# A change to a kernel

A Trainium2 kernel in raw Bass. Each change is traced through the code before it is run; then its result is given, and at the end why.

## The inputs

From the reference program:

~~~python
D_MODEL = 1024
BATCH = 1
SEQ = 256
DEPTH = 1
FOURIER_GROUPS = 4
FOURIER_GROUP_DIM = 128
D_FOURIER = FOURIER_GROUPS * FOURIER_GROUP_DIM
D_CONV = D_MODEL
CONV_WIDTH = 3
N_BRANCHES = 2
D_IN_PROJ = D_FOURIER + 3 * D_CONV + N_BRANCHES * D_MODEL
N_EXPERTS = 16
EC_CAPACITY = 2
D_EXPERT = 2048
N_MOD = 6
RMS_EPS = 1e-6
HEAD_DIM = 64
NSA_HEADS = 8
NSA_KV_GROUPS = 2
NSA_HPG = NSA_HEADS // NSA_KV_GROUPS
NSA_WIDTH = NSA_HEADS * HEAD_DIM
NSA_KV_WIDTH = NSA_KV_GROUPS * HEAD_DIM
CMP_LEN = 32
CMP_STRIDE = 16
CMP_HIDDEN = 2 * HEAD_DIM
SLC_BLOCK = 64
SLC_TOPN = 16
WINDOW = 512
MOBA_HEADS = 8
MOBA_WIDTH = MOBA_HEADS * HEAD_DIM
MOBA_BLOCK = 256
MOBA_TOPK = 3
TOTAL_HEADS = NSA_HEADS + MOBA_HEADS
Q_CHUNK = 32
COL_WIDTHS = (NSA_WIDTH, 6 * NSA_KV_WIDTH, 3 * NSA_HEADS, NSA_WIDTH, 3 * MOBA_WIDTH, MOBA_WIDTH, 2 * D_MODEL)
IN_COLS = NSA_WIDTH + 6 * NSA_KV_WIDTH + 3 * NSA_HEADS + NSA_WIDTH + 3 * MOBA_WIDTH + MOBA_WIDTH + 2 * D_MODEL
DEPTH_3 = 2
def setup_inputs(seed=0):
    out = dict(first_inputs(seed))
    for name, value in second_inputs(seed + 1).items():
        if name != "x":
            out[name + "_2"] = value
    for name, value in third_inputs(seed + 2).items():
        if name != "x":
            out[name + "_3"] = value
    return out
def setup_inputs(seed=0):
    import zlib
    import numpy as np
    out = dict(_drawn_inputs(seed))
    spreads = {}
    factors = {'g_norm_mix': 3.807,
     'b_gate': 8.0,
     'g_norm_moe': 5.534,
     'b_router': 8.0,
     'cmp_pe_k_2': 8.0,
     'na_rpb_3': 6.211,
     'diff_lambda_3': 6.296,
     'diff_subln_3': 2.78,
     'mla_q_norm_3': 8.0,
     'mla_kv_norm_3': 8.0}
    for name, (base, spread) in spreads.items():
        noise = np.random.default_rng([zlib.crc32(name.encode()), seed]).standard_normal(out[name].shape)
        drawn = base * np.exp(spread * noise) if base else spread * noise
        out[name] = __import__('jax').numpy.asarray(drawn.astype(out[name].dtype))
    for name, factor in factors.items():
        out[name] = (out[name] * factor).astype(out[name].dtype)
    return out
~~~

## The kernel

This version passes the check below. Parts that the changes do not touch are left out, as marked.

~~~python
import math
from contextlib import ExitStack
import numpy as np
import concourse.bass as bass
from concourse import mybir
ALU = mybir.AluOpType
ACT = mybir.ActivationFunctionType
AX_X = mybir.AxisListType.X
F32 = mybir.dt.float32
F32R = mybir.dt.float32r
P = 128
T = 256
TT = T // P
D = 1024
KT = D // P
EPS = 1e-6
NE = 16
CAP = 2 * T // NE
FE = 2048
# ... lines 20 to 25 stand in the diff
NCMP = (T - 32) // 16 + 1
DFF = ((8 * D + 3 * 256 - 1) // (3 * 256)) * 256
FT = DFF // P
LAYERS = 2
ARENA = 21640
GATE_UNITS = (4, 5, 10, 11)
NDIL = ((128, 1), (512, 4), (2048, 16))
GRID_W, NA_ROWS, NA_COLS = 64, 8, 16
NA_SPAN = T // GRID_W
REL = 2 * T
NAREL = 2 * GRID_W
def t5_bucket(rel):
    nb, exact = 16, 8
    side = np.where(rel > 0, nb, 0)
    n = np.abs(rel)
    q = np.maximum(n, 1).astype(np.float32) / np.float32(exact)
    large = exact + (np.log(q) / np.float32(math.log(1024 / exact)) * np.float32(nb - exact)).astype(np.int32)
    return side + np.where(n < exact, n, np.minimum(large, nb - 1))
def build_constants():
    c = {}
    tok = np.arange(T)
    c["ident"] = np.eye(P)
    c["ones"] = np.ones((P, P))
    q, k = tok[:, None], tok[None, :]
    causal = np.where(q >= k, (q - k).astype(np.float64), BIG)
    c["dist"] = np.concatenate([causal[:P, :P], causal[P:, :]], axis=1)
    end = np.arange(16) * 16 + 31
# ... lines 53 to 65 left out
    c["fold"] = (np.arange(P)[:, None] % 32 == np.arange(NE)[None, :]).astype(np.float64)
# ... lines 67 to 74 left out
    at, pos = {}, 0
    for n in names:
        at[n] = (pos, c[n].shape[1])
# ... lines 78 to 83 left out
    return kept, at, dft, np.concatenate([hot, add], axis=1).astype(np.float32)
# ... lines 85 to 99 left out
PIECES = ([f"ada{u}" for u in ADA_FIRST] + names("n1_", 4) + names("uf", 2) + names("dfta", 4) + names("dftb", 2)
          + with_ada(names("v", 4) + names("b", 4) + names("c", 4) + names("ga", 4) + names("gb", 4))
          + names("wf", 4) + names("wc", 4) + names("wo", 4) + names("n2_", 4)
          + ["rt", "lg", "pt", "pm"]
# ... lines 104 to 111 left out
assert len(AT) == len(PIECES)
LAT = {n: i for i, n in enumerate(LP)}
LPN = len(LP)
assert LPN % 4 == 0
UNITS = [f"ada{u}" for u in ADA_FIRST] + ["win0"]
# ... lines 117 to 122 left out
N_MOE = len(UNITS)
UPE = 12
# ... lines 125 to 129 left out
assert len(L3) % RING == 0
# ... lines 131 to 195 left out
assert len(CH3) % 2 == 0
# ... lines 197 to 204 left out
def with_splits(plan, chunks, after):
    last = {c[7]: i for i, c in enumerate(chunks)}
    own = [item[1] for item in plan if item[0] == "piece" and item[1] in last]
    full = []
    for item in plan:
        full.append(item)
        if item[0] == "part" and item[1] in own[1:]:
            n, r, count = item[1:]
            if r == 0:
                full.append(("split", (last[n] + 1, 0)))
            if r == min(1, count - 1):
                full.append(("split", (last[n] + 1, 1)))
        if item == ("job", after):
            full += [("split", (last[own[-1]] + 2, i)) for i in range(2)]
    return full
PLAN2 = with_splits(PLAN2, CH2, None)
PLAN3 = with_splits(PLAN3, CH3, 34)
WOVEN3 = PLAN3.index(("part", "qb0", 0, 8))
def program(nc, a, cst_at, out):
    with ExitStack() as ctx:
        def sb(name, cols, parts=P):
            return ctx.enter_context(nc.sbuf_tensor(name, [parts, cols], F32))[:, :]
        def sem(name):
            return ctx.enter_context(nc.semaphore(name))
        def dram(name, shape):
            return nc.dram_tensor(name, shape, F32, kind="Internal").ap()
        def twice(name, cols):
            with nc.sbuf_tensor(name, [P, cols], F32) as t:
                t = t[:, :]
# ... lines 234 to 240 stand in the diff
        stat = sb("stat", 512)
        mt2 = sb("mt2", 2 * 512)
        arena, arena_r = twice("arena", ARENA)
        psum = ctx.enter_context(nc.psum_tensor("psum", [P, 8, 512], F32))[:, :, :]
        def K(name):
            o, n = cst_at[name]
            return cst[:, o:o + n]
        def R(at, kt, c=2):
            return arena_r[:, at:at + c * kt * T].rearrange("p (c k t) -> p c k t", c=c, k=kt)
        ident, ones = K("ident"), K("ones")
        class Place:
            def __init__(self, at):
                self.at = at
            def __call__(self, n):
                self.at += n
                assert self.at <= ARENA, self.at
                return arena[:, self.at - n:self.at]
        pl = Place(0)
        gate_m, gate_f, gbc = pl(D), pl(D), pl(D)
        base1 = pl.at
        uf = pl(TT * 512).rearrange("p (t n) -> p t n", t=TT)
        v_at = pl.at
        vT = pl(KT * T).rearrange("p (k t) -> p k t", k=KT)
        cv = pl(KT * (T + 2)).rearrange("p (k t) -> p k t", k=KT)
        b_at = pl.at
        bT = pl(KT * T).rearrange("p (k t) -> p k t", k=KT)
        convH, convL = R(v_at, KT, 1)[:, 0], R(b_at, KT, 1)[:, 0]
        ga_at = pl.at
        gaT = pl(KT * T).rearrange("p (k t) -> p k t", k=KT)
        gbT = pl(KT * T).rearrange("p (k t) -> p k t", k=KT)
        Bcs = gbT.rearrange("p (g h) t -> p g (h t)", g=4)
        fmR = R(pl.at, 4)
        pl(2 * 4 * T)
        dfts = pl(TT * 2 * T).rearrange("p (k n) -> p k n", k=TT)
        dftg = pl(2 * P).rearrange("p (c n) -> p c n", c=2)
        vrow = pl(2 * P).rearrange("p (c n) -> p c n", c=2)
        t5tab = pl(8)
        t5vec = pl(REL)
# ... lines 279 to 286 stand in the diff
        lamprod = early(LAYERS * 2 * 32).rearrange("p (l c n) -> p l c n", l=LAYERS, c=2)
        assert early.at <= ga_at + KT * T
        xn1 = vT.rearrange("p k t -> p (k t)").rearrange("p (t d) -> p t d", t=TT)
        mtmp = uf.rearrange("p t n -> p (t n)")
        pm = Place(base1)
        xn2 = pm(TT * D).rearrange("p (t d) -> p t d", t=TT)
        xTm = pm(KT * T).rearrange("p (k t) -> p k t", k=KT)
        acc = pm(TT * D).rearrange("p (t d) -> p t d", t=TT)
        sel = pm(TT * CAP).rearrange("p (t c) -> p t c", t=TT)
        rep = pm(TT * P).rearrange("p (t n) -> p t n", t=TT)
        selT = pm(T)
# ... lines 298 to 317 stand in the diff
        qaT = p2(4 * T).rearrange("p (k t) -> p k t", k=4)
        yR = R(3 * D, KT)
        k2 = p2(2 * 2 * T).rearrange("p (c g t) -> p c g t", c=2, g=2)
        kb2 = p2(2 * 16 * 32).rearrange("p (c l n) -> p c l n", c=2, l=16)
        hk = p2(64).rearrange("p (c n) -> p c n", c=2)
        vcn = p2(2 * HD).rearrange("p (g n) -> p g n", g=2)
        vs = p2(TT * P).rearrange("p (t n) -> p t n", t=TT)
        vw = p2(TT * P).rearrange("p (t n) -> p t n", t=TT)
        gn = p2(TT * 24).rearrange("p (t n) -> p t n", t=TT)
        qbT = p2(4 * T).rearrange("p (k t) -> p k t", k=4)
        vbn = p2(TT * 512).rearrange("p (t n) -> p t n", t=TT)
        zB = p2(TT * 512).rearrange("p (t n) -> p t n", t=TT)
        oA = p2(TT * 512).rearrange("p (t n) -> p t n", t=TT)
        oB = p2(TT * 512).rearrange("p (t n) -> p t n", t=TT)
        mAT = p2(KT * T).rearrange("p (k t) -> p k t", k=KT)
        mBT = p2(KT * T).rearrange("p (k t) -> p k t", k=KT)
        xn3 = mAT.rearrange("p k t -> p (k t)").rearrange("p (t d) -> p t d", t=TT)
        mixn = mBT.rearrange("p k t -> p (k t)").rearrange("p (t d) -> p t d", t=TT)
        ksP = arena[:, 0:4 * T].rearrange("p (f g t) -> p f g t", f=2, g=2)
        kwP = p2(4 * T).rearrange("p (f g t) -> p f g t", f=2, g=2)
        kbP = p2(8 * T).rearrange("p (m f t) -> p m f t", m=4, f=2)
        kcP = p2(64).rearrange("p (f n) -> p f n", f=2)
        yjunk = arena[:, 3 * D:5 * D].rearrange("p (t d) -> p t d", t=TT)
        pj = Place(p2.at)
        sbuf = pj(4 * T).rearrange("p (b n) -> p b n", b=4)
        pbuf = pj(2 * T).rearrange("p (b n) -> p b n", b=2)
        p3 = Place(0)
        nab = p3(8 * T).rearrange("p (h t n) -> p h t n", h=4, t=TT)
        p3.at = 3 * D
        q3 = p3(4 * T).rearrange("p (k t) -> p k t", k=4)
        kdP = p3(8 * T).rearrange("p (m f c t) -> p m f c t", m=2, f=2, c=2)
        knP = arena[:, 2 * D:3 * D].rearrange("p (m f t) -> p m f t", m=2, f=2)
# ... lines 350 to 367 left out
        assert p3.at <= act_end
        p3.at = act_end
        t5b = p3(8 * TT * T).rearrange("p (h t n) -> p h t n", h=8, t=TT)
        pj.at = p3.at
        sbuf3 = pj(4 * T).rearrange("p (b n) -> p b n", b=4)
        qmT = pj(4 * T).rearrange("p (k t) -> p k t", k=4)
        kmT = pj(4 * T).rearrange("p (k t) -> p k t", k=4)
        silu = [sbuf3[:, 2 * b:2 * b + 2, :].rearrange("p b n -> p (b n)") for b in range(2)]
        def small(n, _p=[0]):
            _p[0] += n
            assert _p[0] <= 512
            return stat[:, _p[0] - n:_p[0]]
        neghalf = small(2)
        mod = small(48)
        Am, Bm, Af = small(8), small(8), small(8)
        ssq, rstd = small(2), small(2)
        ssq4 = small(8)
        rsum, rrec = small(2), small(2)
        negmax = small(2)
        jmin, jsum, jrec = small(4), small(4), small(4)
        lamneg = small(LAYERS)
        lamsum = small(4)
        lamexp = small(4)
        subg = small(LAYERS * HD).rearrange("p (l n) -> p l n", l=LAYERS)
        hstat = small(16)
        hrstd = small(8)
        halfs = small(8)
        subl = small(HD)
        spare = small(NJ3)
        t5_row = dram("t5_row", (8, REL))
        t5_rep = dram("t5_rep", (8, (P + 1) * REL))
        na_row = dram("na_row", (LAYERS * 4 * 7, NAREL))
# ... lines 400 to 405 stand in the diff
        e_unit = sem("e_unit")
        w3_ready = [sem(f"w3_ready{i}") for i in range(RING)]
        g_ready = sem("g_ready")
        g_free = [sem(f"g_free{i}") for i in range(4)]
        in_x, in_cst, in_vec, in_b1 = sem("in_x"), sem("in_cst"), sem("in_vec"), sem("in_b1")
        in_moe = sem("in_moe")
        consts_set = sem("consts_set")
        n_sq, n_ms, n_rstd, n_xn = sem("n_sq"), sem("n_ms"), sem("n_rstd"), sem("n_xn")
        v_used = sem("v_used")
        v_cols = sem("v_cols")
        c_act = sem("c_act")
        mod_mm = sem("mod_mm")
        mod_done = sem("mod_done")
        conv_done = sem("conv_done")
        z_done = sem("z_done")
        x1_done = sem("x1_done")
        r_lg, r_exp, r_prob, r_sel = sem("r_lg"), sem("r_exp"), sem("r_prob"), sem("r_sel")
        e_rep, e_gath, e_xe, e_selTp, e_selT = (sem(n) for n in ("e_rep", "e_gath", "e_xe", "e_selTp", "e_selT"))
        e_sel, e_xg, e_xeTp = sem("e_sel"), sem("e_xg"), sem("e_xeTp")
        x1_sq, x1_red = sem("x1_sq"), sem("x1_red")
        e_sil, e_gu, e_hTp, e_hT = (sem(n) for n in ("e_sil", "e_gu", "e_hTp", "e_hT"))
        e_y, e_sc, e_acc = (sem(n) for n in ("e_y", "e_sc", "e_acc"))
        x2_done, x3_done = sem("x2_done"), sem("x3_done")
        g3_ready = sem("g3_ready")
        g3_free = [sem(f"g3_free{i}") for i in range(4)]
        w3_dn = sem("w3_dn")
# ... lines 432 to 436 left out
        pad2_set, pad3_set = sem("pad2_set"), sem("pad3_set")
        in_t5, in_na, in_fin, in_lam = sem("in_t5"), sem("in_na"), sem("in_fin"), sem("in_lam")
        in_rel, rel_st, rel_rep, rel_na = sem("in_rel"), sem("rel_st"), sem("rel_rep"), sem("rel_na")
        lam_s, lam_e = sem("lam_s"), sem("lam_e")
        y_out = sem("y_out")
        merge_done = sem("merge_done")
        act_done = sem("act_done")
        k_s, k_min, k_exp, k_t, k_p, k_o, k_done = (sem(n) for n in ("k_s", "k_min", "k_exp", "k_t", "k_p", "k_o", "k_done"))
        in_post = sem("in_post")
        kb_done, gn_done, m_done, y_done, x4_done = (sem(n) for n in ("kb_done", "gn_done", "m_done", "y_done", "x4_done"))
        j_s, j_min, j_exp, j_t, j_p, j_o, j_done = (sem(n) for n in ("j_s", "j_min", "j_exp", "j_t", "j_p", "j_o", "j_done"))
        s_out = sem("s_out")
        rel_src = sem("rel_src")
        def slot(n, m=RING):
            return ring[:, (n % m) * SLOT:(n % m + 1) * SLOT]
        def chunk(blk, c):
            _, n, kt, width, c0, cols, at, _ = (CH1, CH2, CH3)[blk][c]
            lo = (n % RING) * SLOT + at
            w, low = (t[:, lo:lo + kt * width].rearrange("p (k c) -> p k c", k=kt)[:, :, c0:c0 + cols]
                      for t in (ring, ring_r))
            h0 = RING * SLOT + (c % 2) * 2048
            high = ring_r[:, h0:h0 + kt * cols].rearrange("p (k c) -> p k c", k=kt)
            return w, high, low
        PARTS2 = {U2AT["kvwg"]: 4, U2AT["w1"]: 2, U2AT["ab0"]: 2, U2AT["ab1"]: 2}
        def landed(n):
            return 16 * (n // RING + 1)
        def landed2(n):
            return 16 * sum(PARTS2.get(m, 1) for m in range(n % RING, n + 1, RING))
# ... lines 465 to 470 stand in the diff
            else:
                eng.wait_ge(g3_ready, l * LPN + (i + 1))
        def bank_free(eng, i, l=None):
            if i >= 4:
                if l is None:
                    eng.wait_ge(g_free[i % 4], i // 4)
                else:
                    eng.wait_ge(g3_free[i % 4], l * (LPN // 4) + i // 4)
        def taken(eng, *idx, l=None):
            for i in sorted({i % 4: i for i in sorted(idx)}.values()):
                if l is None:
                    eng.wait_ge(g_free[i % 4], i // 4 + 1)
                else:
                    eng.wait_ge(g3_free[i % 4], l * (LPN // 4) + (i // 4 + 1))
        def G(i):
            return psum[:, i % 4, :]
        def halves(blk, c):
            kt = (CH1, CH2, CH3)[blk][c][2]
            return (slice(0, kt // 2), slice(kt // 2, kt))
        def piece_used(eng, blk, c, l=None):
            name = (CH1, CH2, CH3)[blk][c][7]
            if blk < 2:
                piece(eng, AT[name])
            elif name[:2] == "dn":
                eng.wait_ge(w3_dn, l * 10 + (int(name[2:]) + 1))
            else:
# ... lines 497 to 508 left out
        class High(Splitter):
            def split(self, c, i):
                blk, l = self.blk, self.l
                n = (CH1, CH2, CH3)[blk][c][1]
                if i == 0:
                    if blk == 0:
                        self.eng.wait_ge(w_ready[n % RING], landed(n))
                    elif blk == 1:
                        self.eng.wait_ge(w2_ready[n % RING], landed2(n))
                    else:
                        self.eng.wait_ge(w3_ready[n % RING], landed3(n, l))
# ... lines 520 to 524 left out
        class Low(Splitter):
            def split(self, c, i):
                blk, l = self.blk, self.l
                w, high, low = chunk(blk, c)
                base = 0 if l is None else l * (2 * len(CH3))
# ... lines 530 to 566 left out
        block = ctx.enter_context(nc.Block())
        @block.sync
        def _(sp):
            sp.dma_start(cst, a["c_kept"]).then_inc(in_cst, 16)
            def unit(n, *moves):
                if n >= RING:
                    sp.wait_ge(g_ready, LAST[n - RING] + 1)
                for dst, src in moves:
                    sp.dma_start(dst, src).then_inc(w_ready[n % RING], 16)
            def cols(w, c0, n, kt=KT):
                return w.rearrange("l (k p) n -> p (l k) n", p=P)[:, 0:kt, c0:c0 + n]
            def dst(n, kt, c, at=0):
                return slot(n)[:, at:at + kt * c].rearrange("p (k c) -> p k c", k=kt)
# ... lines 580 to 582 left out
            def win(i):
                n = UAT[f"win{i}"]
                unit(n, (dst(n, KT, 512), cols(a["w_in"], 512 * i, 512)))
            for u in ADA_FIRST:
                ada(u)
                if u == ADA_FIRST[1]:
                    sp.dma_start(x, a["x"].rearrange("b (t p) d -> p (b t) d", p=P)).then_inc(in_x, 16)
            for i in range(11):
                win(i)
                if i == 0:
                    sp.dma_start(gate_m, a["b_ada"][:, 2 * D:3 * D].partition_broadcast(P).squeeze(1)).then_inc(in_b1, 16)
                    sp.dma_start(gate_f, a["b_ada"][:, 5 * D:6 * D].partition_broadcast(P).squeeze(1)).then_inc(in_b1, 16)
                    sp.dma_start(dfts, a["c_dft"][:, 0:TT * 2 * T].rearrange("p (k n) -> p k n", k=TT)).then_inc(in_b1, 16)
                    sp.dma_start(dftg, a["c_dft"][:, TT * 2 * T:].rearrange("p (k n) -> p k n", k=2)).then_inc(in_b1, 16)
                    sp.wait_ge(consts_set, 6)
                    sp.dma_start(wr[:, :, 0:NE], a["w_router"].rearrange("l (k p) e -> p (l k) e", p=P)).then_inc(in_moe, 16)
                    sp.dma_start(brow, a["b_router"].partition_broadcast(P).squeeze(1)).then_inc(in_moe, 16)
                    sp.dma_start(gbc, a["g_final"].unsqueeze(0).partition_broadcast(P).squeeze(1)).then_inc(in_moe, 16)
                if UNITS[UAT[f"win{i}"] + 1][:3] == "ada":
                    ada(int(UNITS[UAT[f"win{i}"] + 1][3:]))
            for i in range(2):
                n = UAT[f"wf{i}"]
                unit(n, (dst(n, 4, 512), cols(a["w_fourier"], 512 * i, 512, 4)))
            for nm, w in (("wc", "w_conv_out"), ("wo", "w_o")):
                for i in range(2):
                    n = UAT[f"{nm}{i}"]
                    unit(n, (dst(n, KT, 512), cols(a[w], 512 * i, 512)))
# ... lines 610 to 642 stand in the diff
                    sp.dma_start(d, src).then_inc(w2_ready[n % RING], 16)
            def w2cols(name, c0, n):
                unit2(name, (dst(U2AT[name], KT, n), cols(a["w_in_2"], c0, n)))
            w2cols("qa", 0, 512)
            w2cols("kv", 512, 512)
            n = U2AT["kvwg"]
            unit2("kvwg", (dst(n, KT, 280), cols(a["w_in_2"], 1024, 280)),
                  (dst(n, 1, HD, KT * 280), cols(a["cmp_w2_k_2"], 0, HD, 1)),
                  (dst(n, 1, HD, KT * 280 + HD), cols(a["cmp_w2_k_2"], 0, HD, 1)),
                  (dst(n, 1, HD, KT * 280 + P), cols(a["cmp_w2_v_2"], 0, HD, 1)))
            n = U2AT["w1"]
            unit2("w1", *[(dst(n, 16, P, 2048 * i), a[f"cmp_w1_{c}_2"].rearrange("o (l c) d e -> (c d) (o l) e", c=2))
                          for i, c in enumerate("kv")])
            for nm, c0 in (("za", 1304), ("qb", 1816), ("kb", 2328), ("vb", 2840), ("zb", 3352), ("mg0", 3864),
                           ("mg1", 4376), ("mg2", 4888), ("mg3", 5400)):
                w2cols(nm, c0, 512)
            for i in range(2):
                n = U2AT[f"ab{i}"]
                unit2(f"ab{i}", (dst(n, 4, 512), cols(a["w_branch_a_2"], 512 * i, 512, 4)),
                      (dst(n, 4, 512, 2048), cols(a["w_branch_b_2"], 512 * i, 512, 4)))
            for i in range(2):
                n = U2AT[f"wo2_{i}"]
                unit2(f"wo2_{i}", (dst(n, KT, 512), cols(a["w_o_2"], 512 * i, 512)))
            for l in range(LAYERS):
                def unit3(name, *moves):
                    n = L3AT[name]
                    if n < RING and l == 0:
                        prev = max(m for m in LAST2 if m % RING == n)
                        sp.wait_ge(g_ready, LAST2[prev] + 1)
                    else:
                        m, ll = (n - RING, l) if n >= RING else (n + len(L3) - RING, l - 1)
                        if m in LAST3:
                            sp.wait_ge(g3_ready, ll * LPN + LAST3[m] + 1)
                        else:
                            sp.wait_ge(w3_dn, ll * 10 + 2 * (m - L3AT["dn0"]) + 2)
                    for d, src in moves:
                        sp.dma_start(d, src).then_inc(w3_ready[n % RING], 16)
                def dst3(n, kt, c, at=0):
                    return slot(n)[:, at:at + kt * c].rearrange("p (k c) -> p k c", k=kt)
# ... lines 682 to 691 left out
                if l == 0:
                    sp.wait_ge(x4_done, 1)
                    sp.wait_ge(rel_rep, 16)
                    for h in range(8):
                        for t in range(TT):
                            o = T - 1 - t * P
                            src = t5_rep[h, o:o + P * (REL - 1)].rearrange("(q w) -> q w", w=REL - 1)[:, 0:T]
                            sp.dma_start(t5b[:, h, t, :], src).then_inc(in_t5, 16)
# ... lines 700 to 710 left out
            sp.wait_ge(y_out, 2)
            sp.dma_start(out.rearrange("b (t p) d -> p (b t) d", p=P), x).then_inc(s_out, 16)
            sp.wait_ge(s_out, 16)
        @block.gpsimd
        def _(pool):
# ... lines 716 to 720 left out
            nc.gpsimd.memset(wr.rearrange("p k e -> p (k e)"), 0.0).then_inc(consts_set, 1)
            def rstd_of(k):
                if k == 1:
                    pool.wait_ge(x1_red, 1)
                else:
                    pool.wait_ge(n_sq, 2 * k + 2 if k == 0 else 2 * k)
                nc.gpsimd.tensor_scalar(rstd, ssq, 1.0 / D, EPS, ALU.mult, ALU.add).then_inc(n_ms, 1)
                pool.wait_ge(n_ms, k + 1)
                if k == 0:
                    pool.wait_ge(consts_set, 1)
                nc.gpsimd.tensor_tensor(rstd, rstd, neghalf, ALU.pow).then_inc(n_rstd, 1)
            rstd_of(0)
            pool.wait_ge(consts_set, 4)
            for l in range(LAYERS):
                for h in range(4):
                    r = (l * 4 + h) * 7
                    pool.dma_start(narow[r:r + 7, 48:79], a["na_rpb_3"][l, h, 4:11, :]).then_inc(rel_na, 16)
            pool.wait_ge(rel_na, 16 * 8)
            pool.dma_start(na_row, narow[0:56, :]).then_inc(rel_na, 16)
            pool.wait_ge(rel_src, 1)
            pool.dma_start(t5_row, t5vec[0:8, :]).then_inc(rel_st, 16)
            pool.wait_ge(rel_na, 16 * 9)
            pool.dma_start(na_rep.rearrange("r (q n) -> r q n", q=GRID_W),
                           na_row.unsqueeze(1).broadcast_to([56, GRID_W, NAREL])).then_inc(rel_na, 16)
            pool.wait_ge(rel_st, 16)
            pool.dma_start(t5_rep[:, 0:P * REL].rearrange("r (q n) -> r q n", q=P),
                           t5_row.unsqueeze(1).broadcast_to([8, P, REL])).then_inc(rel_rep, 16)
            pool.wait_ge(rel_na, 16 * 10)
            rstd_of(1)
            pool.wait_ge(n_xn, 2)
            nc.gpsimd.memset(acc.rearrange("p t d -> p (t d)"), 0.0).then_inc(e_acc, 1)
            pool.wait_ge(e_sel, 1)
            for pad in (arena[:, 0:4 * T], kwP.rearrange("p f g t -> p (f g t)"), kbP.rearrange("p m f t -> p (m f t)"),
                        kcP.rearrange("p f n -> p (f n)")):
                nc.gpsimd.memset(pad, 0.0).then_inc(pad2_set, 1)
            rstd_of(2)
            pool.wait_ge(x3_done, TT)
            pool.dma_start(gbc, a["norm_post_2"].partition_broadcast(P).squeeze(1)).then_inc(in_post, 16)
            rstd_of(3)
            def bias_loads(l):
                for h in range(4):
                    for t in range(TT):
                        for r in range(2):
                            row = l * 28 + (h * 7 + 3 - 2 * t - r)
                            src = na_rep[row:row + 4, GRID_W - 1:GRID_W - 1 + GRID_W * (NAREL - 1)]
                            src = src.rearrange("r (q w) -> q r w", w=NAREL - 1)[:, :, 0:GRID_W]
                            pool.dma_start(nab[GRID_W * r:GRID_W * r + GRID_W, h, t, :].rearrange("p (r n) -> p r n", r=4),
                                           src).then_inc(in_na, 16)
            pool.wait_ge(y_done, 1)
            bias_loads(0)
            rstd_of(4)
            def roots(dst_, src, widths, sq, ms, need, at):
                pool.wait_ge(sq, need)
                for lo, hi, w in widths:
                    o = nc.gpsimd.tensor_scalar(dst_[:, lo:hi], src[:, lo:hi], 1.0 / w, EPS, ALU.mult, ALU.add)
                    o.then_inc(ms, 1)
                pool.wait_ge(ms, at)
                n = widths[-1][1]
                return nc.gpsimd.tensor_tensor(dst_[:, 0:n], dst_[:, 0:n], halfs[:, 0:n], ALU.pow)
            for l in range(LAYERS):
                roots(rstd, ssq, [(0, 2, D)], n3_sq, n3_ms, l * 4 + 2, l * 2 + 1).then_inc(n3_rstd, 1)
                pool.wait_ge(n3_xn, l * 2 + 1)
                if l == 0:
                    nc.gpsimd.memset(arena[:, 2 * D:3 * D], 0.0).then_inc(pad3_set, 1)
# ... lines 785 to 794 left out
        def _(act):
            def squares(xn, src=x, sq=n_sq, done=None):
                for t in range(TT):
                    if done is not None:
# ... lines 799 to 802 left out
            for r0, n, t in ((48, 8, a["g_norm_mix"]), (56, 8, a["g_norm_moe"]), (64, 8, a["c"]),
                             (88, 8, None), (96, 16, a["b_gate"])):
                if t is not None:
# ... lines 806 to 892 left out
            for t in range(TT):
                nc.scalar.activation(ex[:, t, :], lg[:, t, :], ACT.Exp, bias=negmax[:, t:t + 1],
                                     accum_out=rsum[:, t:t + 1]).then_inc(r_exp, 1)
            with act.Fori(0, NE) as e:
                act.wait_ge(e_gath, e + 1)
                nc.scalar.copy(xg, psum[:, 3, 0:T]).then_inc(e_xg, 1)
                act.wait_ge(e_unit, e * UPE + 4)
# ... lines 900 to 902 left out
                act.wait_ge(e_unit, e * UPE + UPE)
# ... lines 904 to 910 left out
            def take(name, d, func=ACT.Copy, scale=1.0, src=None, l=None):
                i = AT[name] if l is None else LAT[name]
                piece(act, i, l)
                src = G(i) if src is None else src(G(i))
                free = g_free if l is None else g3_free
                return nc.scalar.activation(d, src, func, scale=scale).then_inc(free[i % 4], 1)
# ... lines 917 to 1000 left out
            with act.Fori(0, LAYERS) as l:
# ... lines 1002 to 1005 left out
                for kind, n, *_ in PLAN3:
# ... lines 1007 to 1019 left out
                    elif n in KP:
# ... lines 1021 to 1023 left out
                        for lo, rows, d in KP[n]:
                            o = nc.scalar.copy(d[lo:lo + rows], two(G(i)[lo:lo + rows, :]))
# ... lines 1026 to 1073 left out
        def _(pe):
            def mm(o, l, r, s=True, e=True):
                return nc.tensor.matmul(o, l, r, start=s, stop=e)
            def unit(n):
                pe.wait_ge(w_ready[n % RING], landed(n))
            def ready(o, l):
                return o.then_inc(g_ready if l is None else g3_ready, 1)
# ... lines 1081 to 1087 left out
            def split_ready(blk, name, l):
                c = (C1AT, C2AT, C3AT)[blk][name]
                pe.wait_ge(c_low[blk], (0 if l is None else l * (2 * len(CH3))) + 2 * (c + 1))
                return chunk(blk, c)[1:]
            def product(o, lhs, rhs, first, last):
# ... lines 1093 to 1095 left out
                return mm(o, ll, rh, False, last)
            def follow(first, k, l):
                if first is not None and k % 2 == 0:
# ... lines 1099 to 1108 left out
            def rows3(i, blk, name, xs, l=None, c0=0, width=256, first=None, counted=None, r=0, count=1):
                wh, wl = opened(i, blk, name, l, r)
                kt = wh.shape[1]
                for t, k in part_of(TT, kt, r, count):
                    ts = slice(t * P, t * P + P)
                    follow(first if t == 0 else None, k, l)
                    if counted is not None and t == 0 and k % 2 == 0:
# ... lines 1116 to 1157 left out
            def mod_first(u):
# ... lines 1159 to 1161 left out
                w = slot(n).rearrange("p (k c) -> p k c", k=KT)
# ... lines 1163 to 1171 left out
            def W(n, kt, c, at=0):
                return slot(n)[:, at:at + kt * c].rearrange("p (k c) -> p k c", k=kt)
            xs = (xR[:, 0], xR[:, 1])
# ... lines 1175 to 1210 left out
            for h in range(4):
                rows3(AT[f"wo{h}"], 0, f"wo{h}", xs, counted=z_done if h == 0 else None)
            pe.wait_ge(n_xn, 2)
            turn_x(AT["n2_0"], xn2)
            taken(pe, *range(AT["n2_0"], AT["n2_0"] + 4))
            pe.wait_ge(in_moe, 16 * 3)
            i = AT["rt"]
            bank_free(pe, i)
            for m in range(2):
                for j in range(4):
                    k = 4 * m + j
                    o = mm(G(i)[32 * j:32 * j + 32, 0:T], wr[:, k, :], xTm[:, k, :], m == 0, m == 1)
            o.then_inc(g_ready, 1)
            i = AT["lg"]
            bank_free(pe, i)
            taken(pe, AT["rt"])
            for t in range(TT):
                o = mm(G(i)[:, t * NE:t * NE + NE], lgp[:, t * P:t * P + P], K("fold"))
            o.then_inc(g_ready, 1)
            pe.wait_ge(r_prob, 1)
            i = AT["pt"]
            bank_free(pe, i)
            for t in range(TT):
                o = nc.tensor.transpose(G(i)[0:NE, t * P:t * P + P], prob[:, t, :], ident)
            o.then_inc(g_ready, 1)
            pe.wait_ge(r_sel, 1)
            i = AT["pm"]
            bank_free(pe, i)
            for t in range(TT):
                o = nc.tensor.transpose(G(i)[:, t * NE:t * NE + NE], cnt[0:NE, t * P:t * P + P], ident[0:NE, 0:NE])
# ... lines 1241 to 1248 stand in the diff
                        o = mm(psum[32 * j:32 * j + 32, 3, 0:T], sel[:, t, :], xn2[:, t, T * j:T * j + T], t == 0, t == 1)
                o.then_inc(e_gath, 1)
                pe.wait_ge(e_rep, e + 1)
                for t in range(TT):
                    o = nc.tensor.transpose(psum[:, 2, t * P:t * P + P], rep[:, t, :], ident)
                o.then_inc(e_selTp, 1)
                pe.wait_ge(e_xg, e + 1)
                for c in range(2):
                    o = nc.tensor.transpose(psum[:, 3, T + c * P:T + c * P + P], xg[:, c * P:c * P + P], ident)
# ... lines 1258 to 1265 stand in the diff
                            o = mm(psum[32 * j:32 * j + 32, i // 4, :], xeT[:, kk, :], w[:, k, 512 * j:512 * j + 512],
                                   kk == 0, kk == KT - 1)
                    o.then_inc(e_unit, 1)
                pe.wait_ge(e_gu, e + 1)
                for s in range(4):
                    o = nc.tensor.transpose(psum[:, 3, s * P:s * P + P], gu[:, s * P:s * P + P], ident)
                o.then_inc(e_hTp, 1)
# ... lines 1273 to 1280 stand in the diff
                                   w[:, s, T * j:T * j + T], q == 0 and s == 0, q == 3 and s == 3)
                    o.then_inc(e_unit, 1)
                pe.wait_ge(e_y, e + 1)
                pe.wait_ge(e_acc, e + 1)
                for t in range(TT):
                    for j in range(4):
# ... lines 1287 to 1292 stand in the diff
                pe.wait_ge(w2_ready[n % RING], landed2(n))
            for h in range(2):
                cols3(AT[f"qa{h}"], 1, f"qa{h}", xs, first=AT["n3_0"] if h == 0 else None)
            cols3(AT["kc"], 1, "kc", xs)
            cols3(AT["ks"], 1, "ksvs", xs, ms=1)
            rows3(AT["vs"], 1, "ksvs", xs, c0=P, width=P)
            cols3(AT["kw"], 1, "kwvw", xs, ms=1)
            rows3(AT["vw"], 1, "kwvw", xs, c0=P, width=P)
            rows3(AT["gnsa"], 1, "gnsa", xs, width=24)
            rows3(AT["za0"], 1, "za0", xs)
            unit2(U2AT["w1"])
            i = AT["hk"]
            bank_free(pe, i)
            pe.wait_ge(kb_done, 1)
            for c in range(2):
                w = W(U2AT["w1"], 16, P, 2048 * c)
                for l in range(16):
                    o = mm(G(i)[:, 32 * c:32 * c + 2 * NCMP], w[:, l, :], kb2[:, c, l, 0:2 * NCMP], l == 0, l == 15)
            o.then_inc(g_ready, 1)
            rows3(AT["za1"], 1, "za1", xs)
            taken(pe, AT["hk"])
            i = AT["kcT"]
            bank_free(pe, i)
            w = slot(U2AT["kvwg"])[:, KT * 280:KT * 280 + 3 * HD]
            mm(G(i)[:, 0:2 * NCMP], w[:, 0:P], hk[:, 0, 0:2 * NCMP]).then_inc(g_ready, 1)
            i = AT["vcn"]
            bank_free(pe, i)
# ... lines 1320 to 1381 left out
            with pe.Fori(0, LAYERS) as l:
                def unit3(n):
                    pe.wait_ge(w3_ready[n % RING], landed3(n, l))
                def W3(n, kt, c, at=0):
                    return slot(n)[:, at:at + kt * c].rearrange("p (k c) -> p k c", k=kt)
# ... lines 1387 to 1473 left out
        def _(dve):
            v = nc.vector
            xs = (xR[:, 0], xR[:, 1])
# ... lines 1477 to 1482 left out
            def modulated(first, A, B, l=None, whole=None):
                for h in range(4):
                    i = first + h
                    piece(dve, i, l)
                    d = temp(h) if whole is None else whole[:, 2 * h:2 * h + 2, :]
                    for m in range(2):
                        k = 2 * h + m
                        if B is None:
# ... lines 1491 to 1494 left out
                    if whole is None:
                        v.drain()
                        o = parts(d, xs, slice(2 * h, 2 * h + 2))
                    o.then_inc((g_free if l is None else g3_free)[i % 4], 1)
# ... lines 1499 to 1586 left out
            for nm, gate in (("wf", gaT), ("wc", gbT)):
                for h in range(4):
# ... lines 1589 to 1595 left out
                    if nm == "wc":
# ... lines 1597 to 1600 left out
                        parts(temp(h), xs, slice(2 * h, 2 * h + 2)).then_inc(z_done, 1)
# ... lines 1602 to 1625 left out
            v.tensor_copy(lgp, G(i)[:, 0:T]).then_inc(g_free[i % 4], 1)
            i = AT["lg"]
            piece(dve, i)
            dve.wait_ge(in_moe, 16 * 3)
            v.tensor_tensor(lg, G(i)[:, 0:TT * NE].rearrange("p (t e) -> p t e", t=TT),
                            brow.unsqueeze(1).broadcast_to([P, TT, NE]), ALU.add).then_inc(g_free[i % 4], 1)
            v.drain()
            v.tensor_reduce(negmax, lg, AX_X, ALU.max, negate=True).then_inc(r_lg, 1)
# ... lines 1634 to 1637 left out
            for t in range(TT):
                o = v.tensor_scalar(prob[:, t, :], ex[:, t, :], rrec[:, t:t + 1], None, ALU.mult)
# ... lines 1640 to 1642 left out
            v.tensor_copy(work[0:NE, :], G(i)[0:NE, 0:T]).then_inc(g_free[i % 4], 1)
            for _ in range(CAP // 8):
                v.drain()
                v.max(top8[0:NE, :], work[0:NE, :])
                v.drain()
                v.match_replace(work[0:NE, :], top8[0:NE, :], work[0:NE, :], -1.0)
            v.drain()
            v.tensor_scalar(mk[0:NE, :], work[0:NE, :], 0.0, None, ALU.is_lt)
            v.drain()
            v.tensor_tensor_scan(cnt[0:NE, :], mk[0:NE, :], mk[0:NE, :], 0.0, ALU.add, ALU.bypass)
            v.drain()
            v.scalar_tensor_tensor(cnt[0:NE, :], mk[0:NE, :], -1000.0, cnt[0:NE, :], ALU.mult, ALU.add).then_inc(r_sel, 1)
            for t in range(TT):
                v.tensor_copy(pp[:, 0:NE, t, 1], prob[:, t, :])
            i = AT["pm"]
            piece(dve, i)
            v.tensor_copy(pp[:, 0:NE, :, 0], G(i)[:, 0:TT * NE].rearrange("p (t e) -> p e t", t=TT)).then_inc(g_free[i % 4], 1)
# ... lines 1660 to 1669 left out
            with dve.Fori(0, NE) as e:
# ... lines 1671 to 1682 left out
                dve.wait_ge(e_unit, e * UPE + 8)
# ... lines 1684 to 1741 left out
            def least(j, J, s_, t_, m_, base=0, sbuf=sbuf):
# ... lines 1743 to 1752 left out
                elif J["bias"] is None:
# ... lines 1754 to 1759 left out
            def finish(j, J, x_, o_, d_, base=0):
# ... lines 1761 to 1764 left out
                if J["coef"] is not None:
# ... lines 1766 to 1844 left out
            with dve.Fori(0, LAYERS) as l:
# ... lines 1846 to 1977 left out
    arrays.update(c_kept=kept, c_dft=dft, c_rel=rel)
# ... lines 1979 to 1984 left out
~~~

## The check

Each version is built for the chip and then run in the instruction-level simulator with its race detector on. The run must end, and the outputs must be finite and agree with the reference within bounds. A version can fail by a data race, a semaphore race, a deadlock, NaN or inf, wrong values, a read of memory that it has not written, or a refusal by the build. The simulator fills memory that was never written with NaN and refuses most reads of bytes that still belong to an earlier tile.

## Change 1, to the kernel above

~~~diff
--- before.py
+++ after.py
@@ -20,6 +20,7 @@
 SLOT = 4096
 RING = 5
 RINGM = 6
+AHEAD = 3
 BIG = 1e30
 NHEAD = 16
 HD = 64
@@ -234,7 +235,8 @@
             return t, ctx.enter_context(nc.sbuf_tensor(name + "_r", [P, cols], F32R))[:, :]
         ring, ring_r = twice("ring", RINGM * SLOT)
         x = sb("x", TT * D).rearrange("p (t d) -> p t d", t=TT)
-        xR = ctx.enter_context(nc.sbuf_tensor("xR", [P, 2 * KT * T], F32R))[:, :].rearrange("p (c k t) -> p c k t", c=2, k=KT)
+        x_moe, xR = twice("xR", 2 * KT * T)
+        xR = xR.rearrange("p (c k t) -> p c k t", c=2, k=KT)
         cst = sb("cst", a["c_kept"].shape[1])
         vec1 = sb("vec1", 112)
         vec2 = sb("vec2", 78)
@@ -279,8 +281,10 @@
         narow = pl(NAREL)
         part = pl(2 * 512).rearrange("p (t n) -> p t n", t=2)
         csil = pl(KT * 32).rearrange("p (k n) -> p k n", k=KT)
-        wr = pl(KT * 32).rearrange("p (k e) -> p k e", k=KT)
-        brow = pl(NE)
+        top = Place(ARENA - KT * 32 - NE)
+        wr = top(KT * 32).rearrange("p (k e) -> p k e", k=KT)
+        brow = top(NE)
+        assert pl.at <= ARENA - KT * 32 - NE
         early = Place(ga_at)
         t5hot, diladd = early(REL), early(REL)
         lamraw = early(LAYERS * P).rearrange("p (l n) -> p l n", l=LAYERS)
@@ -298,20 +302,25 @@
         xg = pm(T)
         xs_e = pm(KT * CAP).rearrange("p (j c n) -> p j c n", j=4, c=2)
         xeT = pm(KT * CAP).rearrange("p (k c) -> p k c", k=KT)
+        routing = Place(pm.at)
         hT = pm(4 * P).rearrange("p (s n) -> p s n", s=4)
         sil = pm(512)
         gu = pm(512)
+        lgp = routing(T)
+        work = routing(T)
+        mk = routing(T)
+        cnt = routing(T)
+        lg = routing(TT * NE).rearrange("p (t e) -> p t e", t=TT)
+        ex = routing(TT * NE).rearrange("p (t e) -> p t e", t=TT)
+        top8 = routing(8)
+        assert routing.at <= pm.at
         ysb = pm(T)
-        lgp = pm(T)
-        lg = pm(TT * NE).rearrange("p (t e) -> p t e", t=TT)
-        ex = pm(TT * NE).rearrange("p (t e) -> p t e", t=TT)
         prob = pm(TT * NE).rearrange("p (t e) -> p t e", t=TT)
-        work = pm(T)
-        mk = pm(T)
-        cnt = pm(T)
-        top8 = pm(8)
         pp = pm((NE + 1) * 4).rearrange("p (e t c) -> p e t c", e=NE + 1, t=TT)
         cur = pm(4)
+        ahead_at = ARENA - KT * 32 - NE - 2 * SLOT
+        assert pm.at <= ahead_at
+        e_ahead = [arena[:, ahead_at:ahead_at + SLOT], arena[:, ahead_at + SLOT:ahead_at + 2 * SLOT], x_moe]
         p2 = Place(D)
         zA = p2(D).rearrange("p (t n) -> p t n", t=TT)
         p2.at = 3 * D
@@ -400,6 +409,7 @@
         na_rep = dram("na_rep", (LAYERS * 4 * 7, GRID_W * NAREL))
         w_ready = [sem(f"w_ready{i}") for i in range(RING)]
         wm_ready = [sem(f"wm_ready{i}") for i in range(RINGM)]
+        wx_ready = [sem(f"wx_ready{i}") for i in range(AHEAD)]
         w2_ready = [sem(f"w2_ready{i}") for i in range(RING)]
         c_high = [sem(f"c_high{i}") for i in range(3)]
         c_low = [sem(f"c_low{i}") for i in range(3)]
@@ -465,6 +475,8 @@
         def landed3(n, l):
             per = 16 * sum(PARTS3.get(m, 1) for m in range(n % RING, len(L3), RING))
             return l * per + 16 * sum(PARTS3.get(m, 1) for m in range(n % RING, n + 1, RING))
+        def moe_slot(e, i):
+            return (i if type(e) is int and e == 0 and i < RINGM else i - AHEAD) % RINGM
         def piece(eng, i, l=None):
             if l is None:
                 eng.wait_ge(g_ready, i + 1)
@@ -610,33 +622,50 @@
             wg = a["w_gate_e"].rearrange("l e (k p) f -> p (l e k) f", p=P)
             wu = a["w_up_e"].rearrange("l e (k p) f -> p (l e k) f", p=P)
             wd = a["w_down_e"].rearrange("l e (k p) d -> p (l e k) d", p=P)
-            def expert_unit(e, i):
+            def expert_unit(e, i, d, landed_):
                 if i < 8:
                     w = wg if i < 4 else wu
                     src = w[:, bass.ds(e * KT + 2 * (i % 4), 2), :]
-                    d = slot(i, RINGM).rearrange("p (k c) -> p k c", k=2)
+                    d = d.rearrange("p (k c) -> p k c", k=2)
                 else:
                     src = wd[:, bass.ds(e * (FE // P) + 4 * (i - 8), 4), :]
-                    d = slot(i, RINGM).rearrange("p (k c) -> p k c", k=4)
-                sp.dma_start(d, src).then_inc(wm_ready[i % RINGM], 16)
-            for i in [(N_MOE + j) % RING for j in range(RING)] + [RING]:
+                    d = d.rearrange("p (k c) -> p k c", k=4)
+                sp.dma_start(d, src).then_inc(landed_, 16)
+            def ring_unit(e, i):
+                n = moe_slot(e, i)
+                expert_unit(e, i, slot(n, RINGM), wm_ready[n])
+            def ahead_unit(j):
+                expert_unit(0, RINGM + j, e_ahead[j], wx_ready[j])
+            free = [(N_MOE + j) % RING for j in range(RING)]
+            for i in free + [RING]:
                 prev = max(n for n in range(N_MOE) if n % RING == i) if i < RING else N_MOE - 1
+                if i == free[3]:
+                    sp.wait_ge(z_done, 4)
+                    sp.wait_ge(rel_st, 16)
+                    sp.wait_ge(rel_na, 16 * 9)
+                    ahead_unit(0)
+                    ahead_unit(1)
                 sp.wait_ge(g_ready, LAST[prev] + 1)
-                expert_unit(0, i)
-            with sp.Fori(0, NE - 1) as e:
-                for i in range(RINGM, UPE):
+                ring_unit(0, i)
+            ahead_unit(2)
+            def ring_units(e, lo, hi):
+                for i in range(lo, hi):
                     sp.wait_ge(e_unit, e * UPE + (i - RINGM + 1))
-                    expert_unit(e, i)
-                for i in range(RINGM):
-                    sp.wait_ge(e_unit, e * UPE + (i + RINGM + 1))
-                    expert_unit(e + 1, i)
-            for i in range(RINGM, UPE):
-                sp.wait_ge(e_unit, (NE - 1) * UPE + (i - RINGM + 1))
-                expert_unit(NE - 1, i)
+                    ring_unit(e, i)
+            for i in range(RINGM + AHEAD, UPE + AHEAD):
+                sp.wait_ge(e_unit, i - RINGM - AHEAD + 1)
+                ring_unit(i // UPE, i % UPE)
+            with sp.Fori(1, NE - 1) as e:
+                ring_units(e, AHEAD, UPE)
+                for i in range(AHEAD):
+                    sp.wait_ge(e_unit, e * UPE + (UPE + i - RINGM + 1))
+                    ring_unit(e + 1, i)
+            ring_units(NE - 1, AHEAD, UPE)
             def unit2(name, *moves):
                 n = U2AT[name]
                 if n < RING:
-                    sp.wait_ge(e_unit, (NE - 1) * UPE + RINGM + n + 1)
+                    last = max(i for i in range(UPE) if moe_slot(1, i) == n)
+                    sp.wait_ge(e_unit, (NE - 1) * UPE + last + 1)
                 else:
                     sp.wait_ge(g_ready, LAST2[n - RING] + 1)
                 for d, src in moves:
@@ -1241,8 +1270,16 @@
             o.then_inc(g_ready, 1)
             taken(pe, *range(AT["rt"], AT["pm"] + 1))
             def landed_e(e, i):
-                pe.wait_ge(wm_ready[i % RINGM], e * (16 * UPE // RINGM) + 16 * (i // RINGM + 1))
-            with pe.Fori(0, NE) as e:
+                if type(e) is int and RINGM <= i < RINGM + AHEAD:
+                    pe.wait_ge(wx_ready[i - RINGM], 16)
+                    return e_ahead[i - RINGM]
+                n = moe_slot(e, i)
+                if type(e) is int:
+                    pe.wait_ge(wm_ready[n], 16 if i < RINGM else 32)
+                else:
+                    pe.wait_ge(wm_ready[n], e * 32 + 16 * ((i + RINGM - AHEAD) // RINGM))
+                return slot(n, RINGM)
+            def expert(e):
                 pe.wait_ge(e_sel, e + 1)
                 for t in range(TT):
                     for j in range(4):
@@ -1258,8 +1295,7 @@
                 o.then_inc(e_xeTp, 1)
                 pe.wait_ge(e_xe, e + 1)
                 for i in range(8):
-                    landed_e(e, i)
-                    w = slot(i, RINGM).rearrange("p (k c) -> p k c", k=2)
+                    w = landed_e(e, i).rearrange("p (k c) -> p k c", k=2)
                     for k in range(2):
                         kk = 2 * (i % 4) + k
                         for j in range(4):
@@ -1273,8 +1309,7 @@
                 pe.wait_ge(e_hT, e + 1)
                 pe.wait_ge(e_selT, e + 1)
                 for q in range(4):
-                    landed_e(e, 8 + q)
-                    w = slot(8 + q, RINGM).rearrange("p (k c) -> p k c", k=4)
+                    w = landed_e(e, 8 + q).rearrange("p (k c) -> p k c", k=4)
                     for s in range(4):
                         for j in range(4):
                             o = mm(psum[32 * j:32 * j + 32, 2, 0:T], hT[:, s, 32 * q:32 * q + 32],
@@ -1287,6 +1322,9 @@
                         o = mm(psum[:, 4 + j, t * T:t * T + T], selT[32 * j:32 * j + 32, t * P:t * P + P],
                                ysb[32 * j:32 * j + 32, :])
                 o.then_inc(e_sc, 1)
+            expert(0)
+            with pe.Fori(1, NE) as e:
+                expert(e)
             pe.wait_ge(n_xn, 3)
             turn_x(AT["n3_0"], xn3)
             def unit2(n):
~~~

### Trace

1. The diff, in order.
 - `AHEAD = 3`: a constant.
 - `x_moe, xR = twice("xR", ...)`: an F32 view over the F32R `xR` bytes.
 - `wr` and `brow` move to a `top` Place at the end of `arena`.
 - `lgp, work, mk, cnt, lg, ex, top8` now share `hT, sil, gu` through `routing`. `e_ahead` takes two slots of `arena` plus `x_moe`.
 - `wx_ready`: three new semaphores. `moe_slot`: a new slot map.
 - SP: units 6, 7, 8 of expert 0 go to `e_ahead`. The loop is re-phased and the `unit2` wait is recomputed.
 - PE: `landed_e` returns the buffer, expert 0 is peeled, and `Fori(1, NE)` runs the rest.

2. Slot map. Expert 0 uses i=0..5 in slots 0..5, 6..8 in `e_ahead`, and 9, 10, 11 in slots 0, 1, 2. For e>=1, `(i - AHEAD) % RINGM` gives 0→3, 1→4, 2→5, 3→0, 6→3, 9→0, 11→2. Counts on `wm_ready`:
 - Slot 0 gets 16 and 32 in expert 0. At e=1, i=3 asks 32+16*(6//6)=48, the third load; i=9 asks 64, the fourth.
 - Slot 3 gets 16 in expert 0. At e=1, i=0 asks 32+0, the second load; i=6 asks 48, the third.
 - At e=15, i=11 asks 480+32=512; slot 2 has had 2*16 loads, which is 512.
 Every wait equals its own load's total.

3. Slot reuse on SP. `range(9, 15)` waits `e_unit >= i-8`. Trip 9 waits for 1 and overwrites slot 0, unit 0. Trip 14 is e=1, i=2, slot 5; it waits for 6, so unit 5 is finished. In the Fori at e=1, i=3 waits 12+(3-6+1)=10; global unit 15 replaces global unit 9 in slot 0. At e=14 the tail loads expert 15, i=0..2, waiting 168+7=175 for i=0 (global 180, occupant 174). The last `ring_units(15, 3, 12)` ends with i=11 at 180+6=186, occupant global 185. `unit2` for n=0 takes last=9 and waits 180+10. No hang or early overwrite is found in the ring.

4. Shapes. `x_moe` has 2*8*256=4096 columns, equal to `SLOT`. Unit 8 is viewed as k=4 by 1024 and units 6 and 7 as k=2 by 2048, matching the sources. The return in `twice` stands after the `with` has closed, so the two tensors share bytes, as for `ring`.

5. Is `x_moe` still in use when `ahead_unit(2)` is issued? It follows the whole loop, whose last trip waits `LAST[N_MOE - 1] + 1`. The last layer-one user of `xs` is `rows3(AT[f"wo{h}"], ...)`, which is the last unit's piece. `parts(temp(h), xs, ...)` finished before `z_done`. PE reads unit 8 after `wx_ready[2] >= 16`. That closes it.

6. Spaces, in columns. `pl`: 3072, uf 4096, v 6144, cv 8208, b 10256, ga 12304, gb 14352, fmR 16400, dfts 17424, dftg 17680, vrow 17936, t5tab 17944, t5vec 18456, narow 18584, part 19608, csil 19864. The assert limit is 21640-272=21368, so it holds. `pm`: 3072, xn2 5120, xTm 7168, acc 9216, sel 9280, rep 9536, selT 9792, xg 10048, xs_e 10304, xeT 10560, hT 11072, sil 11584, gu 12096, ysb 12352, prob 12384, pp 12452, cur 12456. `routing` ends at 10560+1024+64+8=11656, below 12096. `ahead_at` = 21640-272-8192 = 13176, above 12456. All three asserts hold.

7. Routing aliases. ACT writes in `sil` (11072..11584) would meet `mk` and `cnt`. ACT waits `e_unit >= 4`, PE reaches that only after its own `cnt` transposes and `e_sel`, and DVE raises `r_sel` after its `mk` and `cnt` work. The printed order covers this.

8. Earlier users of 13176..21368: gbT's tail, fmR, dfts, dftg, vrow, t5tab, t5vec, narow, part, csil. SP waits `z_done >= 4` (gbT and the `wc` work on DVE), `rel_st >= 16` (the DMA that reads t5vec), `rel_na >= 144` (eight loads plus the `na_row` store, which reads narow), and the g_ready of the earlier ring units, behind fmR's and csil's PE reads. The users of `part` lie partly in omitted lines; no conflict can be shown from them.

9. Which accesses touch that region during the experts? Pool, unchanged: `pool.wait_ge(e_sel, 1)` and then `nc.gpsimd.memset(pad, 0.0)` over `arena[:, 0:4 * T]`, `kwP`, `kbP`, `kcP`. Their addresses from `p2`: at 3072, qaT 4096, k2 5120, kb2 6144, hk 6208, vcn 6336, vs 6592, vw 6848, gn 6896, qbT 7920, vbn 8944, zB 9968, oA 10992, oB 12016, mAT 14064, mBT 16112. So `kwP` is 16112..17136, `kbP` 17136..19184, `kcP` 19184..19248.

10. Do these meet `e_ahead`? Ahead 0 is 13176..17272 and ahead 1 is 17272..21368. `kwP` and the first 136 columns of `kbP` lie in ahead 0; the rest of `kbP` and all of `kcP` lie in ahead 1. Before the change `pm` ended at 12456+1024+64+8=13552, below 16112, so the early clear met no expert data.

11. Is the memset ordered after the reads? PE reads units 6 and 7 in `expert(0)` after `e_sel >= 1`, the gather, `e_xe`, and `wx_ready`. Pool needs only `e_sel >= 1`. The next Pool wait, inside `rstd_of(2)`, comes after the memsets. No printed wait makes Pool follow unit 7 of expert 0, and no PE wait on `pad2_set` precedes the read. SP's DMA into the two buffers carries no Pool order either: its printed waits are `z_done`, `rel_st`, `rel_na` and `g_ready`, while Pool never waits `wx_ready`. The Trainium skill says the engines are independent and unsynchronised access to one memory is a hazard. Pool's clear and PE's reads of the same bytes are therefore unordered.

12. Consequences. If the clear lands late it zeroes up-projection weights of expert 0; if the DMA follows, the values may survive, or the pads may hold weights instead of zeros. Values could thus differ too, but the missing order exists on every schedule, and the race detector is on. The build-side asserts hold, the ring counts hold, and no wait cycle appears. The forecast is a data race between the Pool memsets of `kwP`, `kbP` and `kcP` and the DMA writes or PE reads of `e_ahead[0]` and `e_ahead[1]`.

Verdict before the run: it fails with a data race (chance of passing: 4 in 100).

### Result

The version failed with a data race.

~~~text
RaceCondition: Single-core race (core 0)
WRITE(arena) without proper synchronization with prior op WRITE(arena) that updates wx_ready0 to 16, but this WRITE only waited on wx_ready0 >= 0. The prior op is SDMA packets on HWDGE queue of SP (qSPDynamicHW) engines 0,1,2,3,4,5,6,7,8,9,10,11,12,13,14,15 (#41 on engine 0).
Prior Instruction I-124 :  SP DMACopy wait:S[rel_na]>=144 out=[dt.float32@arena_set+13176:[[21640, 128], [2048, 2], [1, 2048]]] in=[dt.float32@in_w_up_e_set+1048576:[[2048, 128], [262144, 2], [1, 2048]]] queue=qSPDynamicHW mode=Copy oob_is_err=True cce_op=AluOpType.bypass single_packet=False ant_dge_precooked=True  update:S[wx_ready0]+=16
Current Instruction I-512 :  PL Memset out=[dt.float32@arena_set+16112:[[21640, 128], [1, 1024]]] mode=Const constant=0  update:S[pad2_set]++1
~~~

## Trying a fix

Step 11 found it: I-512 is Pool's memset of `kwP` at column 16112, inside `e_ahead[0]`, which I-124 fills from 13176 counting `wx_ready0` to 16. Pool must follow PE's reads of units 6 and 7; `e_unit` at 8 supplies that for all four pads.

~~~diff
--- before.py
+++ after.py
@@ -779,5 +779,5 @@
             pool.wait_ge(n_xn, 2)
             nc.gpsimd.memset(acc.rearrange("p t d -> p (t d)"), 0.0).then_inc(e_acc, 1)
-            pool.wait_ge(e_sel, 1)
+            pool.wait_ge(e_unit, 8)
             for pad in (arena[:, 0:4 * T], kwP.rearrange("p f g t -> p (f g t)"), kbP.rearrange("p m f t -> p (m f t)"),
                         kcP.rearrange("p f n -> p (f n)")):
~~~

PE waits `e_sel`, `wx_ready[0]` and `wx_ready[1]` before unit 7 raises `e_unit` to 8, so the new wait keeps the old order and adds both DMAs and their reads. What expert 0 needs from Pool, such as the `acc` memset, stands earlier in Pool's program than the new wait, so no cycle appears. PE's later increments follow the counted ones. The remaining risk is a left-out user of `part`, `csil` or `xR`, or a fault in the later experts that the early stop hid. Chance of passing: 86 in 100.

The patched version passed the check.

The run confirms that `pool.wait_ge(e_unit, 8)` removes the race and that no later fault shows in the simulator; the patched version was not run on a chip. The patch cures the fault. Pool's clears give up their overlap with expert 0 up to unit 7, while all three buffers loaded ahead stay. The first pad, `arena[:, 0:4 * T]`, meets neither `arena` buffer and could be cleared before the new wait.

## Why change 1 failed

`e_sel` says nothing about a weight load, or about PE's reads of it. In the passing kernel every expert weight sat in `ring`, and `pm` ended at 13552, below `kwP`, so that wait was enough.

The rule is from the Trainium skill's architecture page: engines run in parallel and synchronise only through semaphores. A chip could therefore zero unit 6 or 7 weights before PE uses them, or leave weights in the pads (not run).

The trace in hindsight. The forecast was right, and by the real cause. Steps 9 to 11 decided it, and they hold. Step 8 leaves `part` open and rests partly on left-out lines; step 7's order of routing and expert writes, and step 5's `LAST` value, also lean on lines not printed. The patched version keeps those lines and passes, which settles them for the simulator only. The message names a DMA write; the reads of units 6 and 7, named beside it in step 11, were unordered for the same reason, and the patched version orders both.

To carry over. When a change prefetches data into a region that used to be idle, list every later-phase buffer placed on those columns, and check that each early write to them, a clear or any other, is ordered after the new data's last read, directly or through a chain of waits, and not just after an older event.
